# A change to a kernel

A Trainium2 kernel in Tile. Each change is traced through the code before it is run; then its result is given, and at the end why.

## The inputs

From the reference program:

~~~python
D_MODEL = 1024
BATCH = 1
SEQ = 1024
DEPTH = 1
DEC_BATCH = 8
DEC_SEQ = 16
PAST_LEN = 256
CHUNK = 64
EPS = 1e-6
CONV_W = 4
A_WIDTH = D_MODEL // 4
B_WIDTH = D_MODEL // 2
C_WIDTH = D_MODEL - A_WIDTH - B_WIDTH
A_HEADS = 4
A_HEAD_DIM = A_WIDTH // A_HEADS
LRU_C = 8.0
B_HEAD_DIM = 64
B_HEADS = B_WIDTH // B_HEAD_DIM
B_GROUPS = 2
B_HPG = B_HEADS // B_GROUPS
B_STATE = 128
B_CONV_DIM = B_WIDTH + 2 * B_GROUPS * B_STATE
C_HEADS = 4
C_KDIM = C_WIDTH // C_HEADS
C_VDIM = C_WIDTH // C_HEADS
D_FF = ((-(-8 * D_MODEL // 3)) + 255) // 256 * 256
SPLIT_SIZES = (A_WIDTH, A_WIDTH, B_WIDTH, B_CONV_DIM, B_HEADS, C_WIDTH, C_WIDTH, C_WIDTH, C_WIDTH)
SPLIT_IDX = tuple(int(v) for v in np.cumsum(SPLIT_SIZES)[:-1])
IN_COLS = sum(SPLIT_SIZES)
kernel_name = "hymba_rglru_ssd_hgrn2_stream_step"
~~~

## The kernel

This version passes the check below. Parts that the changes do not touch are left out, as marked.

~~~python
from contextlib import ExitStack
import numpy as np
import concourse.bass as bass
import concourse.tile as tile
from concourse import mybir
from concourse import bacc as _bacc
from concourse._compat import with_exitstack
from concourse.bass_utils import run_bass_kernel_spmd
F32 = mybir.dt.float32
F32R = mybir.dt.float32r
BF16 = mybir.dt.bfloat16
U8 = mybir.dt.uint8
AF = mybir.ActivationFunctionType
ALU = mybir.AluOpType
P = 128
D = 1024
KD = 8
NCHUNK = 3
TPC = 3
CH = TPC * P
NT = NCHUNK * TPC
NTOK = NT * P
NB = 8
DS = 16
DFF = 2816
NF = DFF // P
EPS = 1e-6
NLEV = 7
CORR = [1.0, 1.0 / 3, 1.0 / 5, 1.0 / 7, 1.0 / 9, 1.0 / 11, 1.0 / 13, 1.0 / 15]
V_N1, V_N2, V_CWA, V_CBA, V_BA, V_BX, V_LAM, V_CWB, V_CBB = 0, 8, 16, 24, 26, 28, 30, 32, 64
NV = 72
M_ID, M_UP, M_US, M_ONE, M_BONE, M_SEQ, M_HS, M_RS = 0, 128, 256, 384, 512, 640, 648, 650
NM = 778
TCARGS = dict(schedule_with_timeline_sim=True)
MPR = 2000
SB = 5
PRI = 3000
WV = 4
def _consts():
    i = np.arange(P)
    seq = i // DS
    up = (i[:, None] <= i[None, :]).astype(np.float32)
    same = (seq[:, None] == seq[None, :]).astype(np.float32)
    m = np.zeros((P, NM), np.float32)
    m[:, M_ID:M_ID + P] = np.eye(P)
    m[:, M_UP:M_UP + P] = up
    m[:, M_US:M_US + P] = up * same
    m[:, M_ONE:M_ONE + P] = 1.0
    m[:, M_BONE:M_BONE + P] = same
    m[:, M_SEQ:M_SEQ + NB] = seq[:, None] == np.arange(NB)[None, :]
    m[:, M_HS:M_HS + 2] = (i // 64)[:, None] == np.arange(2)[None, :]
    m[:, M_RS:M_RS + P] = i % DS != 0
    lev = np.zeros((P, NLEV, 64), np.float32)
    for li in range(NLEV):
        h = 64 >> li
        t = i.reshape(-1, 2, h)[:, 1].reshape(-1)
        lev[:, li] = (i[:, None] // (2 * h) == t[None, :] // (2 * h)) & ((i[:, None] // h) % 2 == 0)
    return m, lev
@with_exitstack
def hybrid_step(ctx, tc, xT, xtok, vec, rows, nrow, fnrow, wch, wtk0, wtk1, wout, wgate, wup, wdown,
                wabd, sca, scb, h0, s0b, s0c, cmat, clev,
                y, o_pca, o_ph, o_pcb, o_psb, o_psc, o_sca, o_sh, o_scb, o_ssb, o_ssc):
    nc = tc.nc
    V, S, G, T = nc.vector, nc.scalar, nc.gpsimd, nc.tensor
    dma = nc.sync.dma_start
    cp = ctx.enter_context(tc.tile_pool(name="cp", bufs=1))
    xp = ctx.enter_context(tc.tile_pool(name="xp", bufs=3))
    wp = ctx.enter_context(tc.tile_pool(name="wp", bufs=3))
    io = ctx.enter_context(tc.tile_pool(name="io", bufs=1))
    ps = ctx.enter_context(tc.tile_pool(name="ps", bufs=4, space=bass.MemoryType.PSUM))
    dp = ctx.enter_context(tc.tile_pool(name="dp", bufs=1, space=bass.MemoryType.DRAM))
    x1d = dp.tile([NT, P, D], F32, tag="x1d", name="x1d")
    xbcd = dp.tile([NT, P, 8 * P], F32, tag="xbcd", name="xbcd")
    zd = dp.tile([NT, P, 512], F32, tag="zd", name="zd")
    vod = dp.tile([NT, P, 512], F32, tag="vod", name="vod")
    qkbd = dp.tile([NT, P, 6 * P], F32, tag="qkbd", name="qkbd")
    mixd = dp.tile([NCHUNK, P, 2, 4, CH], F32, tag="mixd", name="mixd")
    ad = dp.tile([72, P], F32, tag="acd", name="acd")
    cm = cp.tile([P, NM], F32, name="cm")
    vc = cp.tile([P, NV], F32, name="vc")
    lev = cp.tile([P, NLEV, 64], U8, name="lev")
    rw = cp.tile([P, 24], F32, name="rw")
    nwr = cp.tile([P, 768], F32, name="nwr")
    wbd = cp.tile([P, 4, P], F32, name="wbd")
    cst = cp.tile([P, 4], F32, name="cst")
# ... lines 86 to 88 left out
    ident = cm[:, M_ID:M_ID + P]
    ones = cm[:, M_ONE:M_ONE + P]
    seqm = cm[:, M_SEQ:M_SEQ + NB]
    hsel = cm[:, M_HS:M_HS + 2]
    n1 = vc[:, V_N1:V_N1 + 8]
    n2 = vc[:, V_N2:V_N2 + 8]
    dtb, dsk = rw[:, 0:8], rw[:, 16:24]
    def bank(tag, name, shape):
        n = int(np.prod(shape))
        t = ps.tile([P, 512], F32, tag=tag, name=name)
        v = t[:, 0:n]
        if len(shape) == 2:
            v = v.rearrange("p (a b) -> p a b", b=shape[1])
        elif len(shape) == 3:
            v = v.rearrange("p (a b c) -> p a b c", b=shape[1], c=shape[2])
        return v
    def mm(out, lhsT, rhs, start=True, stop=True):
        T.matmul(out, lhsT, rhs, start=start, stop=stop)
    def mm3(out, a, b, start, stop):
        (ah, al), (bh, bl) = a, b
        T.matmul(out, ah, bh, start=start, stop=False)
        T.matmul(out, ah, bl, start=False, stop=False)
        T.matmul(out, al, bh, start=False, stop=stop)
    def feed():
        return tc.high_priority(offset=PRI)
    wcount = [0]
    def load_w(src, n, name):
        raw = wp.tile([P, 1056], F32, tag="wraw", name=f"wr_{name}", bufs=2)
        hi = wp.tile([P, 1056], F32R, tag="whi", name=f"wh_{name}")
        lo = wp.tile([P, 1056], F32R, tag="wlo", name=f"wl_{name}")
        with feed():
            dma(raw[:, 0:n], src)
            S.activation(hi[:, 0:n], raw[:, 0:n], AF.Copy)
            wcount[0] += 1
            e = V if wcount[0] % WV == 0 else G
            e.tensor_tensor(lo[:, 0:n], raw[:, 0:n], hi[:, 0:n].bitcast(F32), ALU.subtract)
        return hi, lo
    def wk(w, k, n):
        return w[0][:, k * n:(k + 1) * n], w[1][:, k * n:(k + 1) * n]
    def powc(out, x, c):
        n = x.shape[1]
        G.tensor_tensor(out, x, cst[:, c:c + 1].to_broadcast([P, n]), ALU.pow)
    def rstd_from(out, ss, n):
        V.tensor_scalar(out, ss, 1.0 / n, EPS, ALU.mult, ALU.add)
        powc(out, out, 0)
    def split(dst_hi, dst_lo, src, eng):
        S.activation(dst_hi, src, AF.Copy)
        eng.tensor_tensor(dst_lo, src, dst_hi.bitcast(F32), ALU.subtract)
    p1 = tc.tile_pool(name="p1", bufs=1)
    pr = p1.__enter__()
    rstd1 = pr.tile([P, NT], F32, name="rstd1")
    st = {}
    rrow = pr.tile([P, NTOK], F32, name="rrow")
    def norm1(c):
        for i in range(TPC):
            t = c * TPC + i
            xt = io.tile([P, D], F32, tag="xio", name=f"xs{t}")
            dma(xt, xtok[t])
            S.activation(xt, xt, AF.Square, accum_out=rstd1[:, t:t + 1])
        rs = rstd1[:, c * TPC:(c + 1) * TPC]
        rstd_from(rs, rs, D)
        dg = pr.tile([P, CH], F32, tag="raw", name=f"dg{c}")
        for i in range(TPC):
            V.tensor_scalar(dg[:, i * P:(i + 1) * P], ident, rs[:, i:i + 1], None, ALU.mult)
        pb = bank("b", f"prr{c}", [CH])
        mm(pb, ones, dg)
        V.tensor_copy(rrow[:, c * CH:(c + 1) * CH], pb)
        hT = xp.tile([P, 2, KD, CH], F32R, tag="hT", name=f"hT{c}")
        for k in range(KD):
            xk = io.tile([P, CH], F32, tag="xTin", name=f"xk{c}_{k}", bufs=2)
            dma(xk, xT[c, :, k * CH:(k + 1) * CH])
            S.activation(hT[:, 0, k, :], xk, AF.Copy, scale=n1[:, k:k + 1])
            V.scalar_tensor_tensor(hT[:, 1, k, :], xk, n1[:, k:k + 1], hT[:, 0, k, :].bitcast(F32),
                                   ALU.mult, ALU.subtract)
        st["hT", c] = hT
    def ch_tile(m, name):
        w = load_w(wch[m], 1024, name)
        for c in range(NCHUNK):
            hT = st["hT", c]
            pm = bank("a", f"pm{name}_{c}", [CH])
            for k in range(KD):
                mm3(pm, wk(w, k, P), (hT[:, 0, k, :], hT[:, 1, k, :]), k == 0, k == KD - 1)
            yield c, pm
    def tok_piece(w, n, name):
        for t in range(NT):
            hT, i = st["hT", t // TPC], t % TPC
            pm = bank("a", f"pt{name}_{t}", [n])
            for k in range(KD):
                mm3(pm, (hT[:, 0, k, i * P:(i + 1) * P], hT[:, 1, k, i * P:(i + 1) * P]),
                    wk(w[k // 4], k % 4, n), k == 0, k == KD - 1)
            yield t, pm
    def stile(name, dt=F32):
        return pr.tile([P, NTOK], dt, tag="S", name=name, bufs=SB)
    def plain_tile(m, name):
        out = stile(name)
        for c, pm in ch_tile(m, name):
            cs = slice(c * CH, (c + 1) * CH)
            with feed():
                V.tensor_tensor(out[:, cs], pm, rrow[:, cs], ALU.mult)
        return out
    def conv_tile(m, q, cw, cb, name):
        out = stile(name)
        raw = pr.tile([P, NB * 19 + 3 + 1024], F32, tag="raw", name=f"raw{name}")
        rs = raw[:, 0:NB * 19].rearrange("p (b s) -> p b s", s=19)
# ... lines 193 to 195 left out
        for c, pm in ch_tile(m, name):
# ... lines 197 to 213 left out
    def mix_a(j):
# ... lines 215 to 224 left out
        S.activation(t4, t1, AF.Exp, bias=sp2[:, 2 + j:3 + j], scale=sp2[:, 2 + j:3 + j])
        S.activation(t1, t1, AF.Tanh, bias=sp2[:, j:j + 1], scale=sp2[:, j:j + 1])
# ... lines 227 to 234 left out
        sm = pr.tile([P, NB], F32, tag="sm", name=f"sm{j}")
# ... lines 236 to 249 left out
        S.activation(t4, t4, AF.Tanh, scale=float(np.sqrt(2.0 / np.pi)))
# ... lines 251 to 254 left out
        for hl, v in enumerate((yh, yl)):
            for c in range(NCHUNK):
                dma(mixd[c, :, hl, j, :], v[:, c * CH:(c + 1) * CH].bitcast(F32))
    def to_tiles(dst, src):
        dma(dst.rearrange("t p s -> p t s"), src.rearrange("p (t s) -> p t s", s=P))
    def proj_f(j):
        f = plain_tile(6 - 4 + 12 + j, f"f{j}")
        ct, bc = stile(f"ct{j}"), stile(f"bc{j}")
        S.activation(ct, f, AF.Tanh, scale=0.5)
        S.activation(ct, ct, AF.Abs)
        S.activation(ct, ct, AF.Ln, bias=cst[:, 1:2], scale=0.5)
        V.scalar_tensor_tensor(ct, f, 0.0, ct, ALU.min, ALU.add)
        G.tensor_tensor(f, ct, f, ALU.subtract)
        S.activation(f, f, AF.Exp)
        for t in range(NT):
            V.tensor_tensor_scan(bc[:, t * P:(t + 1) * P], cm[:, M_RS:M_RS + P] if t == 0 else ones,
                                 ct[:, t * P:(t + 1) * P], 0.0, ALU.mult, ALU.add)
        to_tiles(qkbd[:, :, (2 + j) * P:(3 + j) * P], f)
        to_tiles(qkbd[:, :, (4 + j) * P:(5 + j) * P], bc)
    def proj_q(j):
        q = plain_tile(12 + j, f"q{j}")
        S.activation(q, q, AF.Silu)
        to_tiles(qkbd[:, :, j * P:(j + 1) * P], q)
    def proj_vdt():
        w = [load_w(wtk0[h], 1056, f"t0{h}") for h in range(2)]
        for t, pm in tok_piece(w, 264, "v"):
            r = rstd1[:, t:t + 1]
            sg = pr.tile([P, 256], F32, tag="stg", name=f"vs{t}", bufs=3)
            with feed():
                V.scalar_tensor_tensor(dtr[:, t * 8:t * 8 + 8], pm[:, 0:8], r, dtb, ALU.mult, ALU.add)
                S.activation(sg, pm[:, 8:264], AF.Copy, scale=r)
                dma(vod[t, :, 0:256], sg)
    def proj_gate(w, name, dst):
        for t, pm in tok_piece(w, 256, name):
            sg = pr.tile([P, 256], F32, tag="stg", name=f"gs{name}{t}", bufs=3)
            th = pr.tile([P, 256], F32, tag="th", name=f"th{name}{t}", bufs=2)
            with feed():
                S.activation(sg, pm, AF.Copy, scale=rstd1[:, t:t + 1])
                S.activation(th, sg, AF.Tanh, scale=0.5)
                V.scalar_tensor_tensor(sg, th, 1.0, sg, ALU.add, ALU.mult)
                dma(dst[t], sg)
    def proj_og():
        w = [load_w(wtk1[2, h], 1024, f"t3{h}") for h in range(2)]
        proj_gate(w, "og", vod[:, :, 256:512])
    def proj_z():
        for g in range(2):
            w = [load_w(wtk1[g, h], 1024, f"t1{g}{h}") for h in range(2)]
            proj_gate(w, f"z{g}", zd[:, :, g * 256:g * 256 + 256])
    def proj_xbc():
        for m in range(8):
            x = conv_tile(4 + m, 2 + m, [vc[:, V_CWB + j * 8 + m:V_CWB + j * 8 + m + 1] for j in range(4)],
                          vc[:, V_CBB + m:V_CBB + m + 1], f"b{m}")
            with feed():
                S.activation(x, x, AF.Silu)
            to_tiles(xbcd[:, :, m * P:(m + 1) * P], x)
    def halves(ap, m):
        v = ap.rearrange("p j (b two m) -> p (j b) two m", two=2, m=m)
        return v[:, :, 0, :], v[:, :, 1, :]
    def mix_c(t):
        samp, first = t == 0, t == 1
        qkb = pr.tile([P, 6, P], F32, tag="ld1", name=f"qkb{t}", bufs=2)
        dma(qkb.rearrange("p a s -> p (a s)"), qkbd[t])
        vo = pr.tile([P, 512], F32, tag="ld2", name=f"vo{t}", bufs=2)
        dma(vo, vod[t])
        q, kk, bt = qkb[:, 0:2, :], qkb[:, 2:4, :], qkb[:, 4:6, :]
        vt, og = vo[:, 0:256], vo[:, 256:512]
        att = att_c[t % 2]
        l0 = 3 if samp else 0
        for lg in range(l0, NLEV, 2):
            ls = range(lg, min(lg + 2, NLEV))
            W = pr.tile([P, 2, 2, P], F32, tag="W", name=f"W{t}_{lg}", bufs=2)
            for l in ls:
                m = 64 >> l
                b0, b1 = halves(bt, m)
                w0, w1 = halves(W[:, l - lg], m)
                mid = b0[:, :, m - 1:m].to_broadcast([P, P // m, m])
                V.tensor_tensor(w1, b1, mid, ALU.subtract)
                V.tensor_tensor(w0, mid, b0, ALU.subtract)
            S.activation(W[:, 0:len(ls)], W[:, 0:len(ls)], AF.Exp)
            for l in ls:
                m = 64 >> l
                w0, w1 = halves(W[:, l - lg], m)
                V.tensor_tensor(w1, w1, halves(q, m)[1], ALU.mult)
                G.tensor_tensor(w0, w0, halves(kk, m)[0], ALU.mult)
            for r in range(2):
                rs = slice(r * 64, r * 64 + 64)
                pa = bank("b", f"pat{t}_{lg}_{r}", [2, 2, 64])
                for l in ls:
                    m = 64 >> l
                    for j in range(2):
                        w = W[rs, l - lg, j, :]
                        mm(pa[:, l - lg, j, :].rearrange("p (b m) -> p b m", m=m), w,
                           w.rearrange("p (b two m) -> p b two m", two=2, m=m)[:, :, 1, :])
                for l in ls:
                    m = 64 >> l
                    V.copy_predicated(
                        att[:, r::2, :].rearrange("p h (b two m) -> p h b two m", two=2, m=m)[:, :, :, 1, :],
                        lev[:, l, :].rearrange("p (b m) -> p b m", m=m).unsqueeze(1)
                        .to_broadcast([P, 2, 64 // m, m]),
                        pa[:, l - lg].rearrange("p h (b m) -> p h b m", m=m))
        qe = pr.tile([P, 2, P], F32, tag="qe", name=f"qe{t}")
        ke = pr.tile([P, 2, P], F32, tag="ke", name=f"ke{t}")
        G.tensor_tensor(qe, q, kk, ALU.mult)
        pd = bank("b", f"pd{t}", [4])
        for j in range(2):
            mm(pd[:, j * 2:j * 2 + 2], qe[:, j, :], hsel)
        d0 = pr.tile([P, 4], F32, tag="d0", name=f"d0{t}")
# ... lines 362 to 364 left out
        ebl = pr.tile([P, 2, nb], F32, tag="ebl", name=f"ebl{t}")
# ... lines 366 to 372 left out
        qx = pr.tile([P, 2, P], F32, tag="qx", name=f"qx{t}")
# ... lines 374 to 378 left out
        kt = pr.tile([P, 256], F32, tag="kt", name=f"kt{t}")
        S.activation(kt, pk.rearrange("p a b -> p (a b)"), AF.Copy)
        po = [bank("b", f"po{t}_{r}", [2, 64]) for r in range(2)]
        if samp:
            sc0 = pr.tile([P, 2, NB, 64], F32, tag="S", name="sc0", bufs=SB)
# ... lines 384 to 397 left out
        if samp:
            V.tensor_tensor(sc0.rearrange("p j b v -> p (j b) v"), sc0.rearrange("p j b v -> p (j b) v"),
                            ebl.rearrange("p j b -> p (j b)").unsqueeze(2).to_broadcast([P, 16, 64]), ALU.mult)
            for j in range(2):
                pn = bank("b", f"pnc{j}", [NB, 64])
                for hh in range(2):
                    h = 2 * j + hh
                    for b in range(0, NB, 4):
                        vm = pr.tile([P, 4, 64], F32, tag="th", name=f"vm{h}{b}", bufs=2)
# ... lines 407 to 422 left out
        o = pr.tile([P, 4, 64], F32, tag="oc", name=f"oc{t}")
# ... lines 424 to 428 left out
        ss = pr.tile([P, 1], F32, tag="ssc", name=f"ssc{t}", bufs=2)
# ... lines 430 to 433 left out
        pm = bank("b", f"pmc{t}", [2, P])
        for j in range(2):
            T.transpose(pm[:, j, :], of[:, j * P:(j + 1) * P], ident)
        mo = pr.tile([P, 2, 2, P], F32R, tag="mo", name=f"mo{t}")
        split(mo[:, 0], mo[:, 1], pm, V)
        c, i = t // TPC, t % TPC
        for hl in range(2):
            dma(mixd[c, :, hl, 2:4, i * P:(i + 1) * P], mo[:, hl].bitcast(F32))
        if t == NT - 1:
            dma(o_psc, Sc)
    def softplus(out, x, tmp, n):
        e, s, z, p = [tmp[:, j * n:(j + 1) * n] for j in range(4)]
        V.tensor_scalar(e, x, -1.0, None, ALU.mult)
        V.tensor_tensor(e, e, x, ALU.min)
        G.tensor_tensor(e, cst[:, 2:3].to_broadcast([P, n]), e, ALU.pow)
        V.tensor_scalar(s, e, 2.0, None, ALU.add)
        V.reciprocal(s, s)
        V.tensor_tensor(s, s, e, ALU.mult)
        V.tensor_tensor(z, s, s, ALU.mult)
        V.tensor_scalar(p, z, CORR[7], None, ALU.mult)
        for j in range(6, 0, -1):
            V.scalar_tensor_tensor(p, p, CORR[j], z, ALU.add, ALU.mult)
        V.scalar_tensor_tensor(p, p, 1.0, s, ALU.add, ALU.mult)
        V.tensor_scalar(e, x, 0.0, None, ALU.max)
        V.scalar_tensor_tensor(out, p, 2.0, e, ALU.mult, ALU.add)
    NH = 8 * NT
    def ssd_steps():
# ... lines 461 to 464 left out
        pb = bank("b", "pacs", [2, NH])
# ... lines 466 to 476 left out
        at = pr.tile([NH, P], F32, tag="sm2", name="acT")
        V.tensor_copy(at, pt[0:NH, :])
        dma(ad, at)
        dab = pr.tile([P, NB, 8], F32, tag="oc", name="dab")
# ... lines 481 to 485 left out
    def mix_b(t):
        samp, first = t == 0, t == 1
        c, i = t // TPC, t % TPC
        mT = st["mT", c]
        dt, da, acs, tot, ex, tl = [sml[:, j, :] for j in range(6)]
        hc = slice(t * 8, t * 8 + 8)
        cs = slice(i * P, (i + 1) * P)
        xb = pr.tile([P, 8, P], F32, tag="ld1", name=f"xb{t}", bufs=2)
        dma(xb.rearrange("p m s -> p (m s)"), xbcd[t])
        zt = pr.tile([P, 512], F32, tag="ld2", name=f"zt{t}", bufs=2)
        dma(zt, zd[t])
        Lg = []
        for g in range(2):
            L = pr.tile([P, 4, P], F32, tag="W", name=f"L{t}_{g}", bufs=2)
            dma(L, ad[t * 8 + g * 4:t * 8 + g * 4 + 4, :].unsqueeze(0).to_broadcast([P, 4, P]))
            Lg.append(L)
        px = bank("b", f"px{t}", [8, 64])
        for k in range(4):
            T.transpose(px.rearrange("p h d -> p (h d)")[:, k * P:(k + 1) * P], xb[:, k, :], ident)
        xd = pr.tile([P, 8, 64], F32, tag="xd", name=f"xd{t}")
        yv = pr.tile([P, 8, 64], F32, tag="yv", name=f"yv{t}")
        V.tensor_tensor(xd, px, dt[:, hc].unsqueeze(2).to_broadcast([P, 8, 64]), ALU.mult)
        V.tensor_tensor(yv, px, dsk.unsqueeze(2).to_broadcast([P, 8, 64]), ALU.mult)
        xq = pr.tile([P, 8, 64], F32, tag="xq", name=f"xq{t}")
        G.tensor_tensor(xq, xd, tl[:, hc].unsqueeze(2).to_broadcast([P, 8, 64]), ALU.mult)
# ... lines 511 to 514 left out
        Bt = pr.tile([P, 2, P], F32, tag="Bt", name=f"Bt{t}")
        S.activation(Bt, pB[:, 0:2, :], AF.Copy)
        cbm = pr.tile([P, 2, P], F32, tag="cbm", name=f"cbm{t}")
        mk = cm[:, M_US:M_US + P] if samp else cm[:, M_UP:M_UP + P]
        V.tensor_tensor(cbm, pB[:, 2:4, :], mk.unsqueeze(1).to_broadcast([P, 2, P]), ALU.mult)
        for g in range(2):
            L = Lg[g]
# ... lines 522 to 531 left out
        if samp:
            for b in range(NB):
                s0 = st["s0f"][:, b, :]
                sv = s0.rearrange("p (h d) -> p h d", d=64)
                z = zw[b % 2]
                V.tensor_copy(z[:, :, 112:128], xb[:, 6:8, b * DS:(b + 1) * DS])
                for g in range(2):
                    mm(pis[g], z[:, g, 112 - b * DS:240 - b * DS], s0[:, g * 256:g * 256 + 256],
                       b == 0, b == NB - 1)
                bm = pr.tile([P, 2, P], F32, tag="ke", name=f"bm{b}")
# ... lines 542 to 561 left out
        py = bank("b", f"py{t}", [8, 64])
# ... lines 563 to 573 left out
        ss = pr.tile([P, 2], F32, tag="ssb", name=f"ssb{t}", bufs=2)
        jk = xq.rearrange("p h d -> p (h d)")
# ... lines 576 to 579 left out
        for g in range(2):
            V.scalar_tensor_tensor(yf[:, g * 256:g * 256 + 256], yf[:, g * 256:g * 256 + 256], ss[:, g:g + 1],
                                   nwr[:, g * 256:g * 256 + 256], ALU.mult, ALU.mult)
        pm = bank("b", f"pmb{t}", [4, P])
        for k in range(4):
            T.transpose(pm[:, k, :], yf[:, k * P:(k + 1) * P], ident)
        split(mT[:, 0, 2:6, cs], mT[:, 1, 2:6, cs], pm, V)
        if t == NT - 1:
            dma(o_psb, Sb)
    def mixt(c):
        mT = xp.tile([P, 2, KD, CH], F32R, tag="hT", name=f"mT{c}")
        st["mT", c] = mT
        for hl in range(2):
            G.dma_start(mT[:, hl, 0:2, :], mixd[c, :, hl, 0:2, :])
            G.dma_start(mT[:, hl, 6:8, :], mixd[c, :, hl, 2:4, :])
    def w_out(c):
        mT = st["mT", c]
        for q in range(4):
            w = [load_w(wout[q, h], 1024, f"o{q}{h}{c}") for h in range(2)]
            for i in range(TPC):
                t = c * TPC + i
                xr = io.tile([P, 256], F32, tag="xr", name=f"xr{t}_{q}", bufs=2)
                dma(xr, xtok[t, :, q * 256:(q + 1) * 256])
                pm = bank("a", f"pw{t}_{q}", [256])
                for k in range(KD):
                    mm3(pm, (mT[:, 0, k, i * P:(i + 1) * P], mT[:, 1, k, i * P:(i + 1) * P]),
                        wk(w[k // 4], k % 4, 256), k == 0, k == KD - 1)
                with feed():
                    V.tensor_tensor(xr, xr, pm, ALU.add)
                    dma(x1d[t, :, q * 256:(q + 1) * 256], xr)
    def norm2(c):
        h2 = xp.tile([P, 2, KD, CH], F32R, tag="hT", name=f"h2T{c}")
        st["h2", c] = h2
        for i in range(TPC):
            t = c * TPC + i
            cs = slice(i * P, (i + 1) * P)
            xt = io.tile([P, D], F32, tag="xio", name=f"x1_{t}")
            dma(xt, x1d[t])
            r = io.tile([P, 2], F32, tag="r2", name=f"r2_{t}", bufs=2)
            for hf in range(2):
                jk = bank("b", f"jk2{t}_{hf}", [512])
                S.activation(jk, xt[:, hf * 512:hf * 512 + 512], AF.Square, accum_out=r[:, hf:hf + 1])
            V.tensor_tensor(r[:, 0:1], r[:, 0:1], r[:, 1:2], ALU.add)
            rstd_from(r[:, 0:1], r[:, 0:1], D)
            V.tensor_scalar(xt, xt, r[:, 0:1], None, ALU.mult)
            for hf in range(2):
                pm = bank("b", f"ph{t}_{hf}", [4, P])
                for k in range(4):
                    kk = hf * 4 + k
                    T.transpose(pm[:, k, :], xt[:, kk * P:(kk + 1) * P], ident)
                for k in range(4):
                    kk = hf * 4 + k
                    S.activation(h2[:, 0, kk, cs], pm[:, k, :], AF.Copy, scale=n2[:, kk:kk + 1])
                    V.scalar_tensor_tensor(h2[:, 1, kk, cs], pm[:, k, :], n2[:, kk:kk + 1],
                                           h2[:, 0, kk, cs].bitcast(F32), ALU.mult, ALU.subtract)
    dma(vc, vec)
    dma(cm, cmat)
    with feed():
        norm1(0)
    levf = pr.tile([P, NLEV, 64], F32, tag="raw", name="levf")
    dma(levf, clev)
    V.tensor_copy(lev, levf)
    dma(rw, rows.to_broadcast([P, 24]))
    dma(nwr, nrow.to_broadcast([P, 768]))
    G.memset(wbd, 0.0)
    for hh in range(2):
        dma(wbd[hh * 64:hh * 64 + 64, :, hh * 64:hh * 64 + 64], wabd[hh * 64:hh * 64 + 64])
    cvs = pr.tile([P, 10, NB, 3], F32, name="cvs")
    dma(cvs[:, 0:2], sca)
    dma(cvs[:, 2:10], scb)
    cvp = pr.tile([P, 10, 3], F32, name="cvp")
    h0t = pr.tile([P, 2, NB], F32, name="h0t")
    dma(h0t, h0)
    hca = pr.tile([P, 2], F32, name="hca")
    hb = cp.tile([P, 4], F32, name="hb")
    V.tensor_scalar(hb, vc[:, V_BA:V_BA + 4], 0.5, None, ALU.mult)
    spt = pr.tile([P, 4 * NH], F32, name="spt")
    nl = cp.tile([P, 4], F32, name="nl")
    V.tensor_scalar(nl[:, 0:2], vc[:, V_LAM:V_LAM + 2], -1.0, None, ALU.mult)
    softplus(nl[:, 2:4], nl[:, 0:2], spt, 2)
    sp2 = cp.tile([P, 4], F32, name="sp2")
    V.tensor_scalar(sp2[:, 0:2], nl[:, 2:4], 2.0, None, ALU.mult)
    V.tensor_scalar(sp2[:, 2:4], nl[:, 2:4], -4.0, None, ALU.mult)
    arow = cp.tile([P, 8], F32, name="arow")
    G.tensor_tensor(arow, cst[:, 2:3].to_broadcast([P, 8]), rw[:, 8:16], ALU.pow)
    V.tensor_scalar(arow, arow, -1.0, None, ALU.mult)
    Sb = pr.tile([P, 512], F32, name="Sb")
    Sc = pr.tile([P, 2, 64], F32, name="Sc")
    att_c = [pr.tile([P, 4, P], F32, name=f"attc{j}") for j in range(2)]
    for a in att_c:
        G.memset(a, 0.0)
    zw = [pr.tile([P, 2, 240], F32, name=f"zw{j}") for j in range(2)]
    for a in zw:
        G.memset(a, 0.0)
    dtr = pr.tile([P, NH], F32, name="dtr")
    sml = pr.tile([P, 6, NH], F32, name="sml")
    etb = pr.tile([P, NB, 8], F32, name="etb")
# ... lines 677 to 698 left out
    for c in range(NCHUNK):
        mixt(c)
        if c == 0:
            st["s0f"] = xp.tile([P, NB, 512], F32, tag="hT", name="s0f")
            dma(st["s0f"], s0b)
        for t in (1, 0, 2) if c == 0 else range(c * TPC, (c + 1) * TPC):
            mix_b(t)
        if c:
            w_out(c - 1)
            norm2(c - 1)
    w_out(NCHUNK - 1)
    norm2(NCHUNK - 1)
    p1.__exit__(None, None, None)
    p2 = ctx.enter_context(tc.tile_pool(name="p2", bufs=1))
    acc = p2.tile([P, NT, D], F32, name="acc")
    for t in range(NT):
        dma(acc[:, t, :], x1d[t])
    fnr = p2.tile([P, D], F32, name="fnr")
    dma(fnr, fnrow.to_broadcast([P, D]))
    def gate_up(f):
        wg = load_w(wgate[f], 1024, f"g{f}")
        wu = load_w(wup[f], 1024, f"u{f}")
        fh = p2.tile([P, 2, NTOK], F32R, tag="ff", name=f"ff{f}", bufs=3)
        for c in range(NCHUNK):
            h2 = st["h2", c]
            pg = bank("a", f"pg{f}_{c}", [CH])
            pu = bank("a", f"pu{f}_{c}", [CH])
            for k in range(KD):
                mm3(pg, wk(wg, k, P), (h2[:, 0, k, :], h2[:, 1, k, :]), k == 0, k == KD - 1)
            for k in range(KD):
                mm3(pu, wk(wu, k, P), (h2[:, 0, k, :], h2[:, 1, k, :]), k == 0, k == KD - 1)
            sg = p2.tile([P, CH], F32, tag="sg", name=f"sg{f}_{c}", bufs=2)
            S.activation(sg, pg, AF.Silu)
            V.tensor_tensor(sg, sg, pu, ALU.mult)
            split(fh[:, 0, c * CH:(c + 1) * CH], fh[:, 1, c * CH:(c + 1) * CH], sg, G)
        return fh
    def down(f, ffs, wds):
        for t in range(NT):
            for n in range(2):
                pd = bank("b", f"pdn{f}_{t}_{n}", [512])
                for j in range(2):
                    mm3(pd, (ffs[j][:, 0, t * P:(t + 1) * P], ffs[j][:, 1, t * P:(t + 1) * P]),
                        wk(wds[j], n, 512), j == 0, j == 1)
                V.tensor_tensor(acc[:, t, n * 512:(n + 1) * 512], acc[:, t, n * 512:(n + 1) * 512], pd, ALU.add)
            if f == NF - 2:
                r = io.tile([P, 2], F32, tag="r2", name=f"r3_{t}", bufs=2)
                junk = p2.tile([P, D], BF16, tag="junk", name=f"jk3{t}")
                S.activation(junk, acc[:, t, :], AF.Square, accum_out=r[:, 0:1])
                rstd_from(r[:, 0:1], r[:, 0:1], D)
                V.scalar_tensor_tensor(acc[:, t, :], acc[:, t, :], r[:, 0:1], fnr, ALU.mult, ALU.mult)
                dma(y[t], acc[:, t, :])
    prev = None
    for f in range(0, NF, 2):
        a = gate_up(f)
        if prev is not None:
# ... lines 754 to 757 left out
    wds = [load_w(wdown[prev[0] + j], 1024, f"d{prev[0] + j}") for j in range(2)]
    down(prev[0], prev[1], wds)
def _lay(i):
    a = {k: np.ascontiguousarray(np.asarray(v)) for k, v in i.items()}
    cc = np.concatenate
    def vecs(*xs):
        return cc([np.asarray(x).reshape(-1, P) for x in xs], 0).T
    xs = a["x_sample"].reshape(1, P, D)
    xtok = cc([xs, a["x_prompt"].reshape(8, P, D)], 0)
    xT = xtok.reshape(NCHUNK, CH, KD, P).transpose(0, 3, 2, 1).reshape(NCHUNK, P, KD * CH)
    w = a["w_in"][0]
    def cht(w, c0, n):
        return w[:, c0:c0 + n].reshape(KD, P, n // P, P).transpose(2, 1, 0, 3).reshape(n // P, P, KD * P)
    def tok(w):
        n = w.shape[1]
        return w.reshape(2, 4, P, n).transpose(0, 2, 1, 3).reshape(2, P, 4 * n)
    wch = cc([cht(w, 0, 512), cht(w, 1024, 1024), cht(w, 2056, 512)], 0)
    wtk0 = tok(cc([w[:, 2048:2056], w[:, 2568:2824]], 1))
    wtk1 = np.stack([tok(w[:, 512:768]), tok(w[:, 768:1024]), tok(w[:, 2824:3080])])
    wo = a["w_out"][0]
    wout = np.stack([tok(wo[:, q * 256:q * 256 + 256]) for q in range(4)])
    vec = vecs(a["norm1_w"], a["norm2_w"], a["rglru_conv_w"], a["rglru_conv_b"], a["rglru_ba"], a["rglru_bx"],
               a["rglru_lambda"], a["ssd_conv_w"], a["ssd_conv_b"])
    rows = cc([a["ssd_dt_bias"], a["ssd_a_log"], a["ssd_d"]], 1)
    nrow = cc([a["ssd_norm_w"], a["hgrn_norm_w"]], 1)
    wabd = np.stack([a["rglru_wa"][0].reshape(2, P, 64), a["rglru_wx"][0].reshape(2, P, 64)])
    wabd = wabd.reshape(4, P, 64).transpose(1, 0, 2)
    sca = a["state_rglru_conv"][0].reshape(NB, 3, 2, P).transpose(3, 2, 0, 1)
    scb = a["state_ssd_conv"][0].reshape(NB, 3, 8, P).transpose(3, 2, 0, 1)
    h0 = a["state_rglru_h"][0].reshape(NB, 2, P).transpose(2, 1, 0)
    s0b = a["state_ssd"][0].reshape(NB, 512, P).transpose(2, 0, 1)
    s0c = a["state_hgrn"][0].reshape(NB, 2, P, 64).transpose(2, 1, 0, 3)
    cmat, clev = _consts()
    return [xT, xtok, vec, rows, nrow, a["final_norm_w"].reshape(1, D), wch, wtk0, wtk1, wout,
            cht(a["w_ffn_gate"][0], 0, DFF), cht(a["w_ffn_up"][0], 0, DFF), a["w_ffn_down"][0].reshape(NF, P, D),
            wabd, sca, scb, h0, s0b, s0c, cmat, clev]
_OUTS = [(NT, P, D), (P, 2, 3), (P, 2), (P, 8, 3), (P, 512), (P, 2, 64),
         (P, 2, NB, 3), (P, 2, NB), (P, 8, NB, 3), (P, NB, 512), (P, 2, NB, 64)]
def _unlay(o):
    yy, pca, ph, pcb, psb, psc, sca, sh, scb, ssb, ssc = o
    return (yy[1:].reshape(1, 1024, D), yy[0].reshape(NB, DS, D),
            pca.transpose(2, 1, 0).reshape(1, 1, 3, 256), ph.T.reshape(1, 1, 256),
            pcb.transpose(2, 1, 0).reshape(1, 1, 3, 1024), psb.T.reshape(1, 1, 8, 64, 128),
            psc.transpose(1, 0, 2).reshape(1, 1, 4, 64, 64),
            sca.transpose(2, 3, 1, 0).reshape(1, NB, 3, 256), sh.transpose(2, 1, 0).reshape(1, NB, 256),
            scb.transpose(2, 3, 1, 0).reshape(1, NB, 3, 1024),
            ssb.transpose(1, 2, 0).reshape(1, NB, 8, 64, 128),
            ssc.transpose(2, 1, 0, 3).reshape(1, NB, 4, 64, 64))
def kernel(**inputs):
    arrays = [np.ascontiguousarray(x) for x in _lay(inputs)]
    nc = _bacc.Bacc("TRN2", target_bir_lowering=False, num_devices=1)
    feed, aps = {}, []
    for j, x in enumerate(arrays):
        name = f"in_{j}_dram"
        feed[name] = x
        aps.append(nc.dram_tensor(name, x.shape, mybir.dt.from_np(x.dtype), kind="ExternalInput").ap())
    outs = []
    for j, s in enumerate(_OUTS):
        outs.append(nc.dram_tensor(f"out_{j}_dram", s, F32, kind="ExternalOutput").ap())
# ... lines 817 to 819 left out
    return tuple(np.ascontiguousarray(v) for v in _unlay([np.asarray(r[f"out_{j}_dram"]) for j in range(len(_OUTS))]))
~~~

## The check

Each version is built for the chip and then run in the instruction-level simulator with its race detector on. The run must end, and the outputs must be finite and agree with the reference within bounds. A version can fail by a data race, a semaphore race, a deadlock, NaN or inf, wrong values, a read of memory that it has not written, or a refusal by the build. The simulator fills memory that was never written with NaN and refuses most reads of bytes that still belong to an earlier tile. Tile gives a tile its slot at its first write; tiles of one tag take their slots in the order in which the code first writes them, while other ready work may be reordered; a deadlock over slots is found when the kernel is built.

## Change 1, to the kernel above

~~~diff
--- before.py
+++ after.py
@@ -27,13 +27,16 @@
 EPS = 1e-6
 NLEV = 7
 CORR = [1.0, 1.0 / 3, 1.0 / 5, 1.0 / 7, 1.0 / 9, 1.0 / 11, 1.0 / 13, 1.0 / 15]
-V_N1, V_N2, V_CWA, V_CBA, V_BA, V_BX, V_LAM, V_CWB, V_CBB = 0, 8, 16, 24, 26, 28, 30, 32, 64
-NV = 72
+V_N1, V_N2, V_CWA, V_CBA, V_BA, V_BX, V_LAM, V_CWB, V_CBB, V_FN = 0, 8, 16, 24, 26, 28, 30, 32, 64, 72
+NV = 80
 M_ID, M_UP, M_US, M_ONE, M_BONE, M_SEQ, M_HS, M_RS = 0, 128, 256, 384, 512, 640, 648, 650
 NM = 778
 TCARGS = dict(schedule_with_timeline_sim=True)
 MPR = 2000
-SB = 5
+SB = 6
+XB = 2
+TQ = 1
+SQ = 1
 PRI = 3000
 WV = 4
 def _consts():
@@ -57,7 +60,7 @@
         lev[:, li] = (i[:, None] // (2 * h) == t[None, :] // (2 * h)) & ((i[:, None] // h) % 2 == 0)
     return m, lev
 @with_exitstack
-def hybrid_step(ctx, tc, xT, xtok, vec, rows, nrow, fnrow, wch, wtk0, wtk1, wout, wgate, wup, wdown,
+def hybrid_step(ctx, tc, xT, vec, rows, nrow, wch, wtk0, wtk1, wout, wgate, wup, wdown,
                 wabd, sca, scb, h0, s0b, s0c, cmat, clev,
                 y, o_pca, o_ph, o_pcb, o_psb, o_psc, o_sca, o_sh, o_scb, o_ssb, o_ssc):
     nc = tc.nc
@@ -69,12 +72,12 @@
     io = ctx.enter_context(tc.tile_pool(name="io", bufs=1))
     ps = ctx.enter_context(tc.tile_pool(name="ps", bufs=4, space=bass.MemoryType.PSUM))
     dp = ctx.enter_context(tc.tile_pool(name="dp", bufs=1, space=bass.MemoryType.DRAM))
-    x1d = dp.tile([NT, P, D], F32, tag="x1d", name="x1d")
+    x1d = dp.tile([P, KD, NTOK], F32, tag="x1d", name="x1d")
     xbcd = dp.tile([NT, P, 8 * P], F32, tag="xbcd", name="xbcd")
     zd = dp.tile([NT, P, 512], F32, tag="zd", name="zd")
     vod = dp.tile([NT, P, 512], F32, tag="vod", name="vod")
     qkbd = dp.tile([NT, P, 6 * P], F32, tag="qkbd", name="qkbd")
-    mixd = dp.tile([NCHUNK, P, 2, 4, CH], F32, tag="mixd", name="mixd")
+    mixd = dp.tile([NCHUNK, P, 2, KD, CH], F32, tag="mixd", name="mixd")
     ad = dp.tile([72, P], F32, tag="acd", name="acd")
     cm = cp.tile([P, NM], F32, name="cm")
     vc = cp.tile([P, NV], F32, name="vc")
@@ -92,7 +95,10 @@
     hsel = cm[:, M_HS:M_HS + 2]
     n1 = vc[:, V_N1:V_N1 + 8]
     n2 = vc[:, V_N2:V_N2 + 8]
+    fn = vc[:, V_FN:V_FN + 8]
     dtb, dsk = rw[:, 0:8], rw[:, 16:24]
+    rstd1 = cp.tile([P, NT], F32, name="rstd1")
+    rrow = cp.tile([P, NTOK], F32, name="rrow")
     def bank(tag, name, shape):
         n = int(np.prod(shape))
         t = ps.tile([P, 512], F32, tag=tag, name=name)
@@ -136,30 +142,36 @@
         eng.tensor_tensor(dst_lo, src, dst_hi.bitcast(F32), ALU.subtract)
     p1 = tc.tile_pool(name="p1", bufs=1)
     pr = p1.__enter__()
-    rstd1 = pr.tile([P, NT], F32, name="rstd1")
     st = {}
-    rrow = pr.tile([P, NTOK], F32, name="rrow")
-    def norm1(c):
+    def row_scale(rs, sq, c, name):
+        pc = bank("b", f"pss{name}", [TPC])
         for i in range(TPC):
-            t = c * TPC + i
-            xt = io.tile([P, D], F32, tag="xio", name=f"xs{t}")
-            dma(xt, xtok[t])
-            S.activation(xt, xt, AF.Square, accum_out=rstd1[:, t:t + 1])
-        rs = rstd1[:, c * TPC:(c + 1) * TPC]
-        rstd_from(rs, rs, D)
-        dg = pr.tile([P, CH], F32, tag="raw", name=f"dg{c}")
+            mm(pc[:, i:i + 1], sq[:, i * P:(i + 1) * P], ones[:, 0:1])
+        rstd_from(rs, pc, D)
+        dg = io.tile([P, CH], F32, tag="tq", name=f"dg{name}", bufs=TQ)
         for i in range(TPC):
             V.tensor_scalar(dg[:, i * P:(i + 1) * P], ident, rs[:, i:i + 1], None, ALU.mult)
-        pb = bank("b", f"prr{c}", [CH])
+        pb = bank("b", f"prr{name}", [CH])
         mm(pb, ones, dg)
         V.tensor_copy(rrow[:, c * CH:(c + 1) * CH], pb)
+    def add_sq(sq, x, k, name, eng):
+        if k == 0:
+            S.activation(sq, x, AF.Square)
+        else:
+            tq = io.tile([P, CH], F32, tag="tq", name=f"tq{name}_{k}", bufs=TQ)
+            S.activation(tq, x, AF.Square)
+            eng.tensor_tensor(sq, sq, tq, ALU.add)
+    def norm1(c):
         hT = xp.tile([P, 2, KD, CH], F32R, tag="hT", name=f"hT{c}")
+        sq = io.tile([P, CH], F32, tag="sq", name=f"sq1{c}", bufs=SQ)
         for k in range(KD):
-            xk = io.tile([P, CH], F32, tag="xTin", name=f"xk{c}_{k}", bufs=2)
+            xk = io.tile([P, CH], F32, tag="xTin", name=f"xk{c}_{k}", bufs=XB)
             dma(xk, xT[c, :, k * CH:(k + 1) * CH])
             S.activation(hT[:, 0, k, :], xk, AF.Copy, scale=n1[:, k:k + 1])
             V.scalar_tensor_tensor(hT[:, 1, k, :], xk, n1[:, k:k + 1], hT[:, 0, k, :].bitcast(F32),
                                    ALU.mult, ALU.subtract)
+            add_sq(sq, xk, k, f"1{c}", V if c == 0 else G)
+        row_scale(rstd1[:, c * TPC:(c + 1) * TPC], sq, c, f"1{c}")
         st["hT", c] = hT
     def ch_tile(m, name):
         w = load_w(wch[m], 1024, name)
@@ -258,7 +270,7 @@
     def to_tiles(dst, src):
         dma(dst.rearrange("t p s -> p t s"), src.rearrange("p (t s) -> p t s", s=P))
     def proj_f(j):
-        f = plain_tile(6 - 4 + 12 + j, f"f{j}")
+        f = plain_tile(14 + j, f"f{j}")
         ct, bc = stile(f"ct{j}"), stile(f"bc{j}")
         S.activation(ct, f, AF.Tanh, scale=0.5)
         S.activation(ct, ct, AF.Abs)
@@ -279,14 +291,14 @@
         w = [load_w(wtk0[h], 1056, f"t0{h}") for h in range(2)]
         for t, pm in tok_piece(w, 264, "v"):
             r = rstd1[:, t:t + 1]
-            sg = pr.tile([P, 256], F32, tag="stg", name=f"vs{t}", bufs=3)
+            sg = pr.tile([P, 256], F32, tag="stg", name=f"vs{t}", bufs=2)
             with feed():
                 V.scalar_tensor_tensor(dtr[:, t * 8:t * 8 + 8], pm[:, 0:8], r, dtb, ALU.mult, ALU.add)
                 S.activation(sg, pm[:, 8:264], AF.Copy, scale=r)
                 dma(vod[t, :, 0:256], sg)
     def proj_gate(w, name, dst):
         for t, pm in tok_piece(w, 256, name):
-            sg = pr.tile([P, 256], F32, tag="stg", name=f"gs{name}{t}", bufs=3)
+            sg = pr.tile([P, 256], F32, tag="stg", name=f"gs{name}{t}", bufs=2)
             th = pr.tile([P, 256], F32, tag="th", name=f"th{name}{t}", bufs=2)
             with feed():
                 S.activation(sg, pm, AF.Copy, scale=rstd1[:, t:t + 1])
@@ -331,27 +343,23 @@
                 V.tensor_tensor(w1, b1, mid, ALU.subtract)
                 V.tensor_tensor(w0, mid, b0, ALU.subtract)
             S.activation(W[:, 0:len(ls)], W[:, 0:len(ls)], AF.Exp)
+            Q = qbd[(lg // 2) % 2]
+            pa = bank("b", f"pat{t}_{lg}", [2, 2, P])
             for l in ls:
                 m = 64 >> l
-                w0, w1 = halves(W[:, l - lg], m)
-                V.tensor_tensor(w1, w1, halves(q, m)[1], ALU.mult)
+                for r in range(2):
+                    rs = slice(r * 64, r * 64 + 64)
+                    V.tensor_tensor(Q[rs, l - lg, :, r, :].rearrange("p j (b m) -> p j b m", m=m),
+                                    W[rs, l - lg].rearrange("p j (b two m) -> p j b two m", two=2, m=m)[:, :, :, 1],
+                                    q[rs].rearrange("p j (b two m) -> p j b two m", two=2, m=m)[:, :, :, 1], ALU.mult)
+                w0 = halves(W[:, l - lg], m)[0]
                 G.tensor_tensor(w0, w0, halves(kk, m)[0], ALU.mult)
-            for r in range(2):
-                rs = slice(r * 64, r * 64 + 64)
-                pa = bank("b", f"pat{t}_{lg}_{r}", [2, 2, 64])
-                for l in ls:
-                    m = 64 >> l
-                    for j in range(2):
-                        w = W[rs, l - lg, j, :]
-                        mm(pa[:, l - lg, j, :].rearrange("p (b m) -> p b m", m=m), w,
-                           w.rearrange("p (b two m) -> p b two m", two=2, m=m)[:, :, 1, :])
-                for l in ls:
-                    m = 64 >> l
-                    V.copy_predicated(
-                        att[:, r::2, :].rearrange("p h (b two m) -> p h b two m", two=2, m=m)[:, :, :, 1, :],
-                        lev[:, l, :].rearrange("p (b m) -> p b m", m=m).unsqueeze(1)
-                        .to_broadcast([P, 2, 64 // m, m]),
-                        pa[:, l - lg].rearrange("p h (b m) -> p h b m", m=m))
+                for j in range(2):
+                    mm(pa[:, l - lg, j, :], W[:, l - lg, j, :], Q[:, l - lg, j].rearrange("p r s -> p (r s)"))
+                V.copy_predicated(
+                    att.rearrange("p h (b two m) -> p h b two m", two=2, m=m)[:, :, :, 1, :],
+                    lev[:, l, :].rearrange("p (b m) -> p b m", m=m).unsqueeze(1).to_broadcast([P, 4, 64 // m, m]),
+                    pa[:, l - lg].rearrange("p j (r b m) -> p (j r) b m", r=2, m=m))
         qe = pr.tile([P, 2, P], F32, tag="qe", name=f"qe{t}")
         ke = pr.tile([P, 2, P], F32, tag="ke", name=f"ke{t}")
         G.tensor_tensor(qe, q, kk, ALU.mult)
@@ -438,7 +446,7 @@
         split(mo[:, 0], mo[:, 1], pm, V)
         c, i = t // TPC, t % TPC
         for hl in range(2):
-            dma(mixd[c, :, hl, 2:4, i * P:(i + 1) * P], mo[:, hl].bitcast(F32))
+            dma(mixd[c, :, hl, 6:8, i * P:(i + 1) * P], mo[:, hl].bitcast(F32))
         if t == NT - 1:
             dma(o_psc, Sc)
     def softplus(out, x, tmp, n):
@@ -486,7 +494,6 @@
     def mix_b(t):
         samp, first = t == 0, t == 1
         c, i = t // TPC, t % TPC
-        mT = st["mT", c]
         dt, da, acs, tot, ex, tl = [sml[:, j, :] for j in range(6)]
         hc = slice(t * 8, t * 8 + 8)
         cs = slice(i * P, (i + 1) * P)
@@ -502,8 +509,8 @@
         px = bank("b", f"px{t}", [8, 64])
         for k in range(4):
             T.transpose(px.rearrange("p h d -> p (h d)")[:, k * P:(k + 1) * P], xb[:, k, :], ident)
-        xd = pr.tile([P, 8, 64], F32, tag="xd", name=f"xd{t}")
-        yv = pr.tile([P, 8, 64], F32, tag="yv", name=f"yv{t}")
+        xy = pr.tile([P, 2, 8, 64], F32, tag="S", name=f"xy{t}", bufs=SB)
+        xd, yv = xy[:, 0], xy[:, 1]
         V.tensor_tensor(xd, px, dt[:, hc].unsqueeze(2).to_broadcast([P, 8, 64]), ALU.mult)
         V.tensor_tensor(yv, px, dsk.unsqueeze(2).to_broadcast([P, 8, 64]), ALU.mult)
         xq = pr.tile([P, 8, 64], F32, tag="xq", name=f"xq{t}")
@@ -531,7 +538,10 @@
             pis = [pi[:, 0:256], pi[:, 256:512]]
         if samp:
             for b in range(NB):
-                s0 = st["s0f"][:, b, :]
+                if b % 2 == 0:
+                    s0p = pr.tile([P, 2, 512], F32, tag="S", name=f"s0_{b}", bufs=SB)
+                    dma(s0p, s0b[:, b:b + 2, :])
+                s0 = s0p[:, b % 2, :]
                 sv = s0.rearrange("p (h d) -> p h d", d=64)
                 z = zw[b % 2]
                 V.tensor_copy(z[:, :, 112:128], xb[:, 6:8, b * DS:(b + 1) * DS])
@@ -583,59 +593,46 @@
         pm = bank("b", f"pmb{t}", [4, P])
         for k in range(4):
             T.transpose(pm[:, k, :], yf[:, k * P:(k + 1) * P], ident)
-        split(mT[:, 0, 2:6, cs], mT[:, 1, 2:6, cs], pm, V)
+        mo = pr.tile([P, 2, 4, P], F32R, tag="S", name=f"mob{t}", bufs=SB)
+        split(mo[:, 0], mo[:, 1], pm, V)
+        for hl in range(2):
+            dma(mixd[c, :, hl, 2:6, cs], mo[:, hl].bitcast(F32))
         if t == NT - 1:
             dma(o_psb, Sb)
     def mixt(c):
         mT = xp.tile([P, 2, KD, CH], F32R, tag="hT", name=f"mT{c}")
         st["mT", c] = mT
         for hl in range(2):
-            G.dma_start(mT[:, hl, 0:2, :], mixd[c, :, hl, 0:2, :])
-            G.dma_start(mT[:, hl, 6:8, :], mixd[c, :, hl, 2:4, :])
+            for ks in ((0, 2), (2, 6), (6, 8)):
+                G.dma_start(mT[:, hl, ks[0]:ks[1], :], mixd[c, :, hl, ks[0]:ks[1], :])
     def w_out(c):
         mT = st["mT", c]
-        for q in range(4):
-            w = [load_w(wout[q, h], 1024, f"o{q}{h}{c}") for h in range(2)]
-            for i in range(TPC):
-                t = c * TPC + i
-                xr = io.tile([P, 256], F32, tag="xr", name=f"xr{t}_{q}", bufs=2)
-                dma(xr, xtok[t, :, q * 256:(q + 1) * 256])
-                pm = bank("a", f"pw{t}_{q}", [256])
-                for k in range(KD):
-                    mm3(pm, (mT[:, 0, k, i * P:(i + 1) * P], mT[:, 1, k, i * P:(i + 1) * P]),
-                        wk(w[k // 4], k % 4, 256), k == 0, k == KD - 1)
-                with feed():
-                    V.tensor_tensor(xr, xr, pm, ALU.add)
-                    dma(x1d[t, :, q * 256:(q + 1) * 256], xr)
-    def norm2(c):
+        cs = slice(c * CH, (c + 1) * CH)
+        xg = [pr.tile([P, 3, CH], F32, tag="S", name=f"xg{c}_{g}", bufs=SB) for g in range(3)]
+        sq = io.tile([P, CH], F32, tag="sq", name=f"sq2{c}", bufs=SQ)
+        for m in range(KD):
+            xr = xg[m // 3][:, m % 3, :]
+            dma(xr, xT[c, :, m * CH:(m + 1) * CH])
+            w = load_w(wout[m], 1024, f"o{m}{c}")
+            pm = bank("a", f"pw{c}_{m}", [CH])
+            for k in range(KD):
+                mm3(pm, wk(w, k, P), (mT[:, 0, k, :], mT[:, 1, k, :]), k == 0, k == KD - 1)
+            with feed():
+                V.tensor_tensor(xr, xr, pm, ALU.add)
+                dma(x1d[:, m, cs], xr)
+                add_sq(sq, xr, m, f"2{c}", G)
+        r = io.tile([P, TPC], F32, tag="r2", name=f"r2_{c}", bufs=2)
+        row_scale(r, sq, c, f"2{c}")
         h2 = xp.tile([P, 2, KD, CH], F32R, tag="hT", name=f"h2T{c}")
         st["h2", c] = h2
-        for i in range(TPC):
-            t = c * TPC + i
-            cs = slice(i * P, (i + 1) * P)
-            xt = io.tile([P, D], F32, tag="xio", name=f"x1_{t}")
-            dma(xt, x1d[t])
-            r = io.tile([P, 2], F32, tag="r2", name=f"r2_{t}", bufs=2)
-            for hf in range(2):
-                jk = bank("b", f"jk2{t}_{hf}", [512])
-                S.activation(jk, xt[:, hf * 512:hf * 512 + 512], AF.Square, accum_out=r[:, hf:hf + 1])
-            V.tensor_tensor(r[:, 0:1], r[:, 0:1], r[:, 1:2], ALU.add)
-            rstd_from(r[:, 0:1], r[:, 0:1], D)
-            V.tensor_scalar(xt, xt, r[:, 0:1], None, ALU.mult)
-            for hf in range(2):
-                pm = bank("b", f"ph{t}_{hf}", [4, P])
-                for k in range(4):
-                    kk = hf * 4 + k
-                    T.transpose(pm[:, k, :], xt[:, kk * P:(kk + 1) * P], ident)
-                for k in range(4):
-                    kk = hf * 4 + k
-                    S.activation(h2[:, 0, kk, cs], pm[:, k, :], AF.Copy, scale=n2[:, kk:kk + 1])
-                    V.scalar_tensor_tensor(h2[:, 1, kk, cs], pm[:, k, :], n2[:, kk:kk + 1],
-                                           h2[:, 0, kk, cs].bitcast(F32), ALU.mult, ALU.subtract)
+        for m in range(KD):
+            xr = xg[m // 3][:, m % 3, :]
+            V.scalar_tensor_tensor(xr, xr, n2[:, m:m + 1], rrow[:, cs], ALU.mult, ALU.mult)
+            split(h2[:, 0, m, :], h2[:, 1, m, :], xr, V if m % 2 else G)
     dma(vc, vec)
-    dma(cm, cmat)
     with feed():
         norm1(0)
+    dma(cm, cmat)
     levf = pr.tile([P, NLEV, 64], F32, tag="raw", name="levf")
     dma(levf, clev)
     V.tensor_copy(lev, levf)
@@ -668,6 +665,9 @@
     att_c = [pr.tile([P, 4, P], F32, name=f"attc{j}") for j in range(2)]
     for a in att_c:
         G.memset(a, 0.0)
+    qbd = [pr.tile([P, 2, 2, 2, 64], F32, name=f"qbd{j}") for j in range(2)]
+    for a in qbd:
+        G.memset(a, 0.0)
     zw = [pr.tile([P, 2, 240], F32, name=f"zw{j}") for j in range(2)]
     for a in zw:
         G.memset(a, 0.0)
@@ -697,24 +697,18 @@
     dma(o_pca, cvp[:, 0:2])
     dma(o_pcb, cvp[:, 2:10])
     for c in range(NCHUNK):
+        for t in (1, 0, 2) if c == 0 else range(c * TPC, (c + 1) * TPC):
+            with tc.high_priority(offset=MPR):
+                mix_b(t)
         mixt(c)
-        if c == 0:
-            st["s0f"] = xp.tile([P, NB, 512], F32, tag="hT", name="s0f")
-            dma(st["s0f"], s0b)
-        for t in (1, 0, 2) if c == 0 else range(c * TPC, (c + 1) * TPC):
-            mix_b(t)
         if c:
             w_out(c - 1)
-            norm2(c - 1)
     w_out(NCHUNK - 1)
-    norm2(NCHUNK - 1)
     p1.__exit__(None, None, None)
     p2 = ctx.enter_context(tc.tile_pool(name="p2", bufs=1))
-    acc = p2.tile([P, NT, D], F32, name="acc")
-    for t in range(NT):
-        dma(acc[:, t, :], x1d[t])
-    fnr = p2.tile([P, D], F32, name="fnr")
-    dma(fnr, fnrow.to_broadcast([P, D]))
+    acc = p2.tile([P, KD, NTOK], F32, name="acc")
+    for m in range(KD):
+        dma(acc[:, m, :], x1d[:, m, :])
     def gate_up(f):
         wg = load_w(wgate[f], 1024, f"g{f}")
         wu = load_w(wup[f], 1024, f"u{f}")
@@ -733,20 +727,23 @@
             split(fh[:, 0, c * CH:(c + 1) * CH], fh[:, 1, c * CH:(c + 1) * CH], sg, G)
         return fh
     def down(f, ffs, wds):
-        for t in range(NT):
-            for n in range(2):
-                pd = bank("b", f"pdn{f}_{t}_{n}", [512])
+        for c in range(NCHUNK):
+            cs = slice(c * CH, (c + 1) * CH)
+            sq = io.tile([P, CH], F32, tag="sq", name=f"sq3{f}{c}", bufs=SQ) if f == NF - 2 else None
+            for m in range(KD):
+                pd = bank("b", f"pdn{f}_{c}_{m}", [CH])
                 for j in range(2):
-                    mm3(pd, (ffs[j][:, 0, t * P:(t + 1) * P], ffs[j][:, 1, t * P:(t + 1) * P]),
-                        wk(wds[j], n, 512), j == 0, j == 1)
-                V.tensor_tensor(acc[:, t, n * 512:(n + 1) * 512], acc[:, t, n * 512:(n + 1) * 512], pd, ALU.add)
+                    mm3(pd, wk(wds[j], m, P), (ffs[j][:, 0, cs], ffs[j][:, 1, cs]), j == 0, j == 1)
+                V.tensor_tensor(acc[:, m, cs], acc[:, m, cs], pd, ALU.add)
+                if f == NF - 2:
+                    add_sq(sq, acc[:, m, cs], m, f"3{c}", V)
             if f == NF - 2:
-                r = io.tile([P, 2], F32, tag="r2", name=f"r3_{t}", bufs=2)
-                junk = p2.tile([P, D], BF16, tag="junk", name=f"jk3{t}")
-                S.activation(junk, acc[:, t, :], AF.Square, accum_out=r[:, 0:1])
-                rstd_from(r[:, 0:1], r[:, 0:1], D)
-                V.scalar_tensor_tensor(acc[:, t, :], acc[:, t, :], r[:, 0:1], fnr, ALU.mult, ALU.mult)
-                dma(y[t], acc[:, t, :])
+                r = io.tile([P, TPC], F32, tag="r2", name=f"r3_{c}", bufs=2)
+                row_scale(r, sq, c, f"3{c}")
+                for m in range(KD):
+                    V.scalar_tensor_tensor(acc[:, m, cs], acc[:, m, cs], fn[:, m:m + 1], rrow[:, cs],
+                                           ALU.mult, ALU.mult)
+                    dma(y[c, :, m, :], acc[:, m, cs])
     prev = None
     for f in range(0, NF, 2):
         a = gate_up(f)
@@ -775,9 +772,9 @@
     wtk0 = tok(cc([w[:, 2048:2056], w[:, 2568:2824]], 1))
     wtk1 = np.stack([tok(w[:, 512:768]), tok(w[:, 768:1024]), tok(w[:, 2824:3080])])
     wo = a["w_out"][0]
-    wout = np.stack([tok(wo[:, q * 256:q * 256 + 256]) for q in range(4)])
+    wout = cht(wo, 0, D)
     vec = vecs(a["norm1_w"], a["norm2_w"], a["rglru_conv_w"], a["rglru_conv_b"], a["rglru_ba"], a["rglru_bx"],
-               a["rglru_lambda"], a["ssd_conv_w"], a["ssd_conv_b"])
+               a["rglru_lambda"], a["ssd_conv_w"], a["ssd_conv_b"], a["final_norm_w"])
     rows = cc([a["ssd_dt_bias"], a["ssd_a_log"], a["ssd_d"]], 1)
     nrow = cc([a["ssd_norm_w"], a["hgrn_norm_w"]], 1)
     wabd = np.stack([a["rglru_wa"][0].reshape(2, P, 64), a["rglru_wx"][0].reshape(2, P, 64)])
@@ -788,14 +785,15 @@
     s0b = a["state_ssd"][0].reshape(NB, 512, P).transpose(2, 0, 1)
     s0c = a["state_hgrn"][0].reshape(NB, 2, P, 64).transpose(2, 1, 0, 3)
     cmat, clev = _consts()
-    return [xT, xtok, vec, rows, nrow, a["final_norm_w"].reshape(1, D), wch, wtk0, wtk1, wout,
+    return [xT, vec, rows, nrow, wch, wtk0, wtk1, wout,
             cht(a["w_ffn_gate"][0], 0, DFF), cht(a["w_ffn_up"][0], 0, DFF), a["w_ffn_down"][0].reshape(NF, P, D),
             wabd, sca, scb, h0, s0b, s0c, cmat, clev]
-_OUTS = [(NT, P, D), (P, 2, 3), (P, 2), (P, 8, 3), (P, 512), (P, 2, 64),
+_OUTS = [(NCHUNK, P, KD, CH), (P, 2, 3), (P, 2), (P, 8, 3), (P, 512), (P, 2, 64),
          (P, 2, NB, 3), (P, 2, NB), (P, 8, NB, 3), (P, NB, 512), (P, 2, NB, 64)]
 def _unlay(o):
     yy, pca, ph, pcb, psb, psc, sca, sh, scb, ssb, ssc = o
-    return (yy[1:].reshape(1, 1024, D), yy[0].reshape(NB, DS, D),
+    yy = yy.transpose(0, 3, 2, 1).reshape(NTOK, D)
+    return (yy[P:].reshape(1, 1024, D), yy[:P].reshape(NB, DS, D),
             pca.transpose(2, 1, 0).reshape(1, 1, 3, 256), ph.T.reshape(1, 1, 256),
             pcb.transpose(2, 1, 0).reshape(1, 1, 3, 1024), psb.T.reshape(1, 1, 8, 64, 128),
             psc.transpose(1, 0, 2).reshape(1, 1, 4, 64, 64),
~~~

### Trace

**Step 1. The diff, hunk by hunk.**
- Constants: `V_FN`=72, `NV`=80, `SB` 5→6, new `XB`=2, `TQ`=1, `SQ`=1.
- Signature: `xtok` and `fnrow` dropped.
- DRAM: `x1d` becomes `[P, KD, NTOK]`; `mixd` holds KD rows instead of 4.
- `rstd1`, `rrow` move from `p1` to `cp`; `fn` is a view of `vc`.
- `row_scale` and `add_sq` are new (tags `tq`, `sq`, PSUM tag `b`); `norm1` calls both.
- `proj_f` index rewritten; `stg` bufs 3→2.
- `mix_c`: `qbd` operand, one `[2,2,P]` bank per level pair; `mixd` rows 6:8.
- `mix_b`: `xy`, `s0p`, `mob` on tag `S`; output goes to `mixd` rows 2:6.
- `mixt` loads three row ranges; `w_out` is feature-major and absorbs `norm2`.
- Start: `dma(cm, cmat)` moves below `norm1(0)`; `qbd` gets memsets.
- Main loop: `mix_b` before `mixt`, under a priority offset.
- `acc` and `down` are feature-major; the host layout changes to match.

**Step 2. Vector table.** `vecs` lists 8, 8, then through `V_CBB`=64 with 8 columns, ending at 72; the appended final norm gives 8 more columns, 72..79. `NV`=80 agrees, and `fn` takes 72:80.

**Step 3. `row_scale` operands.** `pc = bank("b", ..., [TPC])` is 3 fp32 columns. For i=0, 1, 2, `mm(pc[:, i:i+1], sq[:, i*P:(i+1)*P], ones[:, 0:1])` has K=128, M=128, N=1, giving each token's sum over features. Does the start flag of i=1 damage column 0? The Trainium skill's PSUM page says that `first_mm` clears bits and leaves data; each column is one complete matmul, so nothing further accumulates onto it. `rstd_from(rs, pc, D)` reads PSUM on VectorE, and the GpSimd `pow` touches only `rs` and `cst`, both in SBUF. Legal on both engines.

**Step 4. `sq` and `tq` slots.** With k=0 `sq` is written by `AF.Square`; k=1..7 each write and consume a `tq`, then `dg` takes the same one slot. No `tq` is held while the next is needed. The next chunk's `sq` waits for the three matmuls of `row_scale`, which depend on no later `sq`. No cycle arises.

**Step 5. Who writes `ones` and `ident` before `row_scale` reads them?** `ones = cm[:, M_ONE:M_ONE + P]` and `ident = cm[:, M_ID:M_ID + P]` are views of `cm`. The startup code is now `dma(vc, vec)`, then `norm1(0)` under `feed()`, then `dma(cm, cmat)`. Inside `norm1(0)`, after k=7, `row_scale(rstd1[:, 0:3], sq, 0, "10")` runs. Its first matmul reads `ones[:, 0:1]`, column 384 of `cm`. Then `V.tensor_scalar(dg[...], ident, rs[:, i:i+1], ...)` reads columns 0..127, and `mm(pb, ones, dg)` reads columns 384..511.

Could another line have filled `cm`? The only printed write of `cm` is `dma(cm, cmat)`. Lines 86 to 88 are left out; the diff does not alter them, and nothing printed puts a load of `cm` there.

Could scheduling lift the load ahead? Dependencies follow the order in which the instructions are written: the reads precede the write, so this is a write-after-read edge and the DMA must stay behind those reads. `feed()` additionally favours the norm. In the earlier version `dma(cm, cmat)` stood before `norm1(0)`, so the same views had a read-after-write edge. That edge is gone. The first matmul therefore reads bytes that nothing wrote, under every schedule.

**Step 6. The level matmuls in `mix_c`.** `Q` is `[P, 2, 2, 2, 64]`; for r=0 partitions 0..63 write column block 0, for r=1 partitions 64..127 write block 1. The other blocks stay 0 from the memset. The full K=128 product thus separates the heads. `pa` is 2·2·128=512 fp32, one bank. `(j r)` merges strides 128 and 64 and yields head 2j+r, as `att[:, r::2]` did. `w1` no longer carries q, yet its rows are masked by `lev`, which is nonzero only where `(i // h) % 2 == 0`. For t=0 the groups are lg=3 and 5, using `qbd[1]` and `qbd[0]`. Consistent.

**Step 7. Tag `S`.** A slot is NTOK·4=4608 B. `xy`, `s0p` and `mob` are 4096 B each; `xg` is 3·384·4=4608 B. In `mix_b(0)`, `xy`, rolling `s0p` tiles and then `mob` need at most a few of six slots. `w_out` holds three `xg`. First writes come at m=0, 3, 6 with no other `S` request written between them, so earlier tiles can drain.

**Step 8. `hT` slots.** The order of tiles is hT0..2, mT0, mT1, h2T0, mT2, h2T1, h2T2 over 3 slots. h2T0 coexists with mT1; mT2 takes mT0's slot after `w_out(0)` finishes its matmuls; h2T1 takes mT1's slot, and h2T2 takes mT2's. It drains.

**Step 9. `mixd` and main loop.** `mix_b` writes rows 2:6, `mix_c` rows 6:8, and `mix_a` writes `mixd[c, :, hl, j, :]`, rows 0:2. `mixt(c)` is written after all three `mix_b` calls of chunk c, so each loaded range has its writer first. Parts of `mix_a` and `mix_b` are left out and are not guessed at.

**Step 10. `w_out`, `down`, host.** `wout = cht(wo, 0, D)` gives 8 blocks of `[128, 1024]`, matching `wk(w, k, P)`. `x1d[:, m, cs]` is written for m=0..7, c=0..2 before `acc` loads it. For m=7 `xg[2][:, 1, :]` is in bounds. `down` slices `wds[j]` at m·128 up to 1024. `y[c, :, m, :]` fits `(NCHUNK, P, KD, CH)`, and `_unlay`'s transpose restores token order.

**Step 11. Space.** In the first phase: +4608 (`S`), +4096 (`qbd`), +3072 (`tq`, `sq`), −4096 (`xd`, `yv`), −1024 (`stg`), −6144 (`xio`, `xr`), about +0.5 KiB. Growth is small and the full total cannot be formed from the printed lines.

**Step 12. Weighing.** The layout rewrite and slot orders hold where visible. The one fault is step 5's: the constants matrix is read in `norm1(0)` before its load. It is certain on every schedule and comes at the start of the kernel, ahead of any output. NaN downstream would be a consequence of that read, so the forecast is a read of never-written memory, with a builder refusal of the unwritten tile as the lesser alternative.

Verdict before the run: it reads memory that it has not written, or goes out of bounds (chance of passing: 4 in 100).

### Result

The version read memory that it had not written, or went out of bounds.

~~~text
RuntimeError: Attempt to read data for sbuf tensor cm_79 (id: 6) accessed memory that's uninitialized
~~~

## Why change 1 failed

Another version passed the same check. Against the failing version:

~~~diff
--- before.py
+++ after.py
@@ -630,9 +630,9 @@
             V.scalar_tensor_tensor(xr, xr, n2[:, m:m + 1], rrow[:, cs], ALU.mult, ALU.mult)
             split(h2[:, 0, m, :], h2[:, 1, m, :], xr, V if m % 2 else G)
     dma(vc, vec)
+    dma(cm, cmat)
     with feed():
         norm1(0)
-    dma(cm, cmat)
     levf = pr.tile([P, NLEV, 64], F32, tag="raw", name="levf")
     dma(levf, clev)
     V.tensor_copy(lev, levf)
~~~

The only printed write of `cm` is `dma(cm, cmat)`. The failing version writes it after `norm1(0)`.

With k=0..7 done, `norm1(0)` calls `row_scale`. Its first matmul reads `ones[:, 0:1]`, column 384 of `cm`. The `V.tensor_scalar(dg[...], ident, ...)` then reads columns 0..127, and `mm(pb, ones, dg)` reads 384..511. Tile takes dependencies from the order in which instructions are written, so these reads wait for no load. The load, written later, waits for them instead. The message names `cm_79` as uninitialized; the reading instruction is not named, and the `ones[:, 0:1]` matmul is the likely one.

The deciding rule comes from the code and the message: the bytes of a tile that a matmul or a vector instruction reads, as here, must be written, in program order, before that read.

The repair puts `dma(cm, cmat)` ahead of `norm1(0)`, which restores a read-after-write edge. That is a cure, not a silenced check. The original kernel also read `ident` and `ones` in `norm1(0)` and was protected by the load standing in that same place.

A chip would be harmed too (not run): no load has put the constants in SBUF when they are read, so `rstd1` and `rrow` for chunk 0 would be computed from whatever bytes lay there.

The trace in hindsight. Step 5 decided it: it lists the reads of `cm` inside `norm1(0)`, finds the only printed write after them, and shows why scheduling cannot lift the load. Its reading relied on the left-out lines 86 to 88 holding no load of `cm`; the message settles that doubt. Step 12's lesser alternative, "a builder refusal of the unwritten tile", was a guess; the simulator objected instead.

Step 11's sum recounts to 512 bytes, and step 8's slot order holds. Steps 7 and 9 touch parts left out of `mix_b` and `mix_a`. No second fault was named, and the passing version runs the remaining changes through the check.

To carry over. When a change moves the load of a shared constants tile, or adds early readers of its views, resolve each view such as `ones` and `ident` to its tile and confirm that the tile's load is written before the first call that reads it. A priority block does not replace that order.
